# A change to a kernel

A Trainium2 kernel in Tile for eight cores. Each change is traced through the code before it is run; then its result is given, and at the end why.

## The inputs

From the reference program:

~~~python
D_MODEL = 1024
BATCH = 1
SEQ = 256
DEPTH = 2
N_A_LAYERS = max(1, DEPTH // 2)
N_B_LAYERS = DEPTH - N_A_LAYERS
D_RNN = D_MODEL
N_RG_BLOCKS = 8
RG_BW = D_RNN // N_RG_BLOCKS
CONV_WIDTH = 4
RG_C = 8.0
N_HEADS = 8
HEAD_DIM = 128
D_ATTN = N_HEADS * HEAD_DIM
MOBA_BLOCK = 256
MOBA_TOPK = 3
Q_CHUNK = 64
ROPE_THETA = 10000.0
EPS = 1e-6
NEG_INF = -1e30
kernel_name = "hawk_moba_yoco_hybrid"
_drawn_inputs = setup_float32
def setup_float32(seed: int = 0) -> dict:
    key = jax.random.key(0)
    ks = jax.random.split(key, 24)
    f32 = jnp.float32
    nA, nB = N_A_LAYERS, N_B_LAYERS
    def nrm(k, shape, scale):
        return jax.random.normal(k, shape, f32) * scale
    x = jax.random.normal(ks[0], (BATCH, SEQ, D_MODEL), f32)
    a_norm = 1.0 + nrm(ks[1], (nA, D_MODEL), 0.02)
    a_in_w = nrm(ks[2], (nA, D_MODEL, 2 * D_RNN), D_MODEL ** -0.5)
    a_conv_w = nrm(ks[3], (nA, CONV_WIDTH, D_RNN), CONV_WIDTH ** -0.5)
    a_conv_b = nrm(ks[4], (nA, D_RNN), 0.02)
    a_r_w = nrm(ks[5], (nA, N_RG_BLOCKS, RG_BW, RG_BW), RG_BW ** -0.5)
    a_r_b = nrm(ks[6], (nA, D_RNN), 0.02)
    a_i_w = nrm(ks[7], (nA, N_RG_BLOCKS, RG_BW, RG_BW), RG_BW ** -0.5)
    a_i_b = nrm(ks[8], (nA, D_RNN), 0.02)
    a_c = jax.random.uniform(ks[9], (nA, D_RNN), f32, 0.9, 0.999)
    a_base = a_c ** (1.0 / RG_C)
    a_lambda = jnp.log(a_base) - jnp.log1p(-a_base)
    a_out_w = nrm(ks[10], (nA, D_RNN, D_MODEL), D_RNN ** -0.5)
    kv_norm = 1.0 + nrm(ks[11], (D_MODEL,), 0.02)
    kv_w = nrm(ks[12], (D_MODEL, 2 * D_ATTN), D_MODEL ** -0.5)
    k_norm = 1.0 + nrm(ks[13], (HEAD_DIM,), 0.02)
    b_norm = 1.0 + nrm(ks[14], (nB, D_MODEL), 0.02)
    b_in_w = nrm(ks[15], (nB, D_MODEL, 2 * D_ATTN), D_MODEL ** -0.5)
    q_norm = 1.0 + nrm(ks[16], (nB, HEAD_DIM), 0.02)
    b_out_w = nrm(ks[17], (nB, D_ATTN, D_MODEL), D_ATTN ** -0.5)
    return {"x": x, "a_norm": a_norm, "a_in_w": a_in_w, "a_conv_w": a_conv_w, "a_conv_b": a_conv_b,
            "a_r_w": a_r_w, "a_r_b": a_r_b, "a_i_w": a_i_w, "a_i_b": a_i_b, "a_lambda": a_lambda,
            "a_out_w": a_out_w, "kv_norm": kv_norm, "kv_w": kv_w, "k_norm": k_norm,
            "b_norm": b_norm, "b_in_w": b_in_w, "q_norm": q_norm, "b_out_w": b_out_w}
def setup_float32(seed=0):
    import zlib
    import numpy as np
    out = dict(_drawn_inputs(seed))
    spreads = {}
    factors = {'a_norm': 6.02,
     'a_r_b': 8.0,
     'a_i_b': 8.0,
     'kv_norm': 8.0,
     'k_norm': 8.0,
     'b_norm': 8.0,
     'q_norm': 8.0}
    for name, (base, spread) in spreads.items():
        noise = np.random.default_rng([zlib.crc32(name.encode()), seed]).standard_normal(out[name].shape)
        drawn = base * np.exp(spread * noise) if base else spread * noise
        out[name] = __import__('jax').numpy.asarray(drawn.astype(out[name].dtype))
    for name, factor in factors.items():
        out[name] = (out[name] * factor).astype(out[name].dtype)
    return out
def setup_inputs():
    return {k: jnp.asarray(v).astype(jnp.bfloat16) for k, v in setup_float32(0).items()}
~~~

## The kernel

This version passes the check below.

~~~python
import math
import numpy as np
import concourse.bass as bass
from concourse import mybir
BF = mybir.dt.bfloat16
HF = mybir.dt.float16
F32 = mybir.dt.float32
AF = mybir.ActivationFunctionType
ALU = mybir.AluOpType
P = 128
EPS = 1e-6
NEG = -1e30
RG_C = 8.0
TAB = 8.0
SYNC = mybir.DependencyInfo(mybir.DependencyClass.Sync, mybir.DependencyReason.DATA)
def input_shard_spec():
    c = ("core_a", "core_b", "hbm")
    return {
        "a_conv_w": (None, None, c),
        "a_conv_b": (None, c),
        "a_r_w": (None, c, None, None),
        "a_r_b": (None, c),
        "a_i_w": (None, c, None, None),
        "a_i_b": (None, c),
        "a_lambda": (None, c),
        "a_out_w": (None, None, c),
        "b_out_w": (None, None, c),
    }
def rope_table():
    half = 64
    inv = 10000.0 ** (-np.arange(half, dtype=np.float32) / np.float32(half))
    ang = inv[:, None].astype(np.float32) * np.arange(256, dtype=np.float32)[None, :]
    ang = np.concatenate([ang, ang], axis=0)
    return (np.stack([np.cos(ang), np.sin(ang)], axis=1) / TAB).astype(np.float16)
def kernel(tc, ins, outs):
    nc = tc.nc
    tab_d = nc.inline_tensor(rope_table(), name="rope_tab")
    with tc.tile_pool(name="sb", bufs=1) as sb, tc.tile_pool(
        name="ps", bufs=1, space=bass.MemoryType.PSUM
    ) as pp:
        with tc.manual_schedule():
            body(tc, nc, ins, outs[0], tab_d, sb, pp)
def body(tc, nc, ins, out, tab_d, sb, pp):
    def ps(bank, shape, dt=F32):
        return pp.tile(shape, dt, name="ps_" + bank, tag=bank)
    def st(shape, dt, name):
        return sb.tile(shape, dt, name=name)
    V, S, G, PE, SY = nc.vector, nc.scalar, nc.gpsimd, nc.tensor, nc.sync
    x = ins["x"]
    y = [st([P, P], HF, f"y{t}") for t in range(2)]
    yg = [st([P, 8, P], HF, f"yg{t}") for t in range(2)]
    x2b = [st([P, P], HF, f"x2b{t}") for t in range(2)]
    x2g = [st([P, 8, P], HF, f"x2g{t}") for t in range(2)]
    og = [st([P, m], HF, f"og{i}") for i, m in enumerate((P, 64, 64))]
    ogg = [st([P, 8, m], HF, f"ogg{i}") for i, m in enumerate((P, 64, 64))]
    ob = [st([m, P], BF, f"ob{i}") for i, m in enumerate((P, 64, 64))]
    obg = [st([m, 8, P], BF, f"obg{i}") for i, m in enumerate((P, 64, 64))]
    pm = st([P, 2], F32, "pm")
    pmg = st([P, 8, 2], F32, "pmg")
    bufs = yg + x2g + [pmg] + ogg + obg
    xt = [st([P, 1024], BF, f"x{t}") for t in range(2)]
    wA = st([P, 2, 8, P], BF, "wA")
    prmA = st([8, P], BF, "prmA")
    prmT = st([4, P], BF, "prmT")
    prmL = st([1, P], BF, "prmL")
    prmB = st([3, P], BF, "prmB")
    prmC = st([18, P], BF, "prmC")
    rw = st([P, 2, P], BF, "rw")
    wAo = st([P, 8, P], BF, "wAo")
    wBo = st([P, 8, P], BF, "wBo")
    W4r = st([P, 4, 8, P], BF, "W4r")
    W4 = st([P, 4, 8, P], HF, "W4")
    tab = st([P, 2, 256], HF, "tab")
    wa_src = ins["a_in_w"][0].rearrange("(k p) n -> p k n", p=P)
    kv_src = ins["kv_w"].rearrange("(k p) n -> p k n", p=P)
    b_src = ins["b_in_w"][0].rearrange("(k p) n -> p k n", p=P)
    ident = st([P, P], BF, "ident")
    mask = st([P, P], BF, "mask")
    rot = st([P, P], BF, "rot")
    idh = st([P, P], HF, "idh")
    ones = st([P, P], BF, "ones")
    epsb = st([P, 1], F32, "epsb")
    xbn = st([P, 4 + 256], HF, "xbn")
    wrm = st([P, 512], BF, "wrm")
    G.dma_start(prmA[:], ins["a_norm"][0].rearrange("(k p) -> k p", p=P))
    for h in range(2):
        hs_ = slice(512 * h, 512 * h + 512)
        SY.dma_start(xt[0][:, hs_], x[0, 0:P, hs_])
    SY.dma_start(xt[1][:], x[0, P : 2 * P, :])
    S.preload_act_table_set("natural_log_exp_and_others")
    acol = S.partition_id() * P
    for h in range(2):
        ks = slice(4 * h, 4 * h + 4)
        S.dma_start(wA[:, 0, ks], wa_src[:, ks, bass.ds(acol, P)])
    SY.dma_start(prmT[:], ins["a_conv_w"][0])
    col = SY.partition_id() * P
    SY.dma_start(rw[:, 0], ins["a_r_w"][0, 0])
    SY.dma_start(wA[:, 1, 0:4], wa_src[:, 0:4, bass.ds(col + 1024, P)])
    SY.dma_start(rw[:, 1], ins["a_i_w"][0, 0])
    SY.dma_start(wA[:, 1, 4:8], wa_src[:, 4:8, bass.ds(col + 1024, P)])
    SY.dma_start(W4r[:, 0], kv_src[:, :, bass.ds(col, P)])
    SY.dma_start(prmC[0:8], ins["kv_norm"].rearrange("(k p) -> k p", p=P))
    SY.dma_start(prmC[8:16], ins["b_norm"][0].rearrange("(k p) -> k p", p=P))
    SY.dma_start(prmC[16:17], ins["k_norm"][:].unsqueeze(0))
    SY.dma_start(prmC[17:18], ins["q_norm"][:, :])
    SY.dma_start(tab[:], tab_d[:, :, :])
    SY.dma_start(W4r[:, 1], b_src[:, :, bass.ds(col, P)])
    SY.dma_start(wAo[:], ins["a_out_w"][0].rearrange("(k p) n -> p k n", p=P))
    SY.dma_start(W4r[:, 2], b_src[:, :, bass.ds(col + 1024, P)])
    G.memset(ident[:], 0.0)
    G.affine_select(
        ident[:], ident[:], pattern=[[-1, P]], base=0, channel_multiplier=1,
        compare_op=ALU.not_equal, fill=1.0,
    )
    G.dma_start(prmL[:], ins["a_lambda"][:, :])
    for row, nm in enumerate(("a_conv_b", "a_r_b", "a_i_b")):
        G.dma_start(prmB[row : row + 1], ins[nm][:, :])
    G.memset(mask[:], 0.0)
    G.affine_select(
        mask[:], mask[:], pattern=[[-1, P]], base=0, channel_multiplier=1,
        compare_op=ALU.is_ge, fill=NEG,
    )
    identf = st([P, P], F32, "identf")
    V.memset(ones[:], 1.0)
    V.memset(wrm[:], 0.0)
    V.memset(epsb[:], EPS)
    V.memset(xbn[:, 0:4], 0.0)
    V.tensor_copy(idh[:], ident[:])
    V.tensor_copy(identf[:], ident[:])
    wps = ps("h", [P, 512])
    def warm(n, w=512):
        for _ in range(n):
            PE.matmul(wps[:, 0:w], ones[:], wrm[:, 0:w], start=True, stop=True)
    warm(4)
    an = st([P, 8], BF, "an")
    xT = st([P, 8, 2, P], HF, "xT")
    ss = st([P, 3], F32, "ss")
    junk = st([P, 1024], BF, "junk")
    xp = [[ps("bcde"[2 * t + h], [P, 4, P], BF) for h in range(2)] for t in range(2)]
    for k in range(8):
        PE.transpose(xp[0][k // 4][:, k % 4], xt[0][:, k * P : (k + 1) * P], ident[:])
        if k == 3:
            anp = ps("a", [P, 8], BF)
            PE.transpose(anp[:], prmA[:], ident[0:8, 0:8])
    ssb = ps("g", [P, 2, P])
    def bsum(t):
        PE.matmul(
            ssb[:, t], ss[:, t : t + 1].to_broadcast([P, P]), identf[:], start=True, stop=True
        )
    def evac(t, h):
        ks = slice(4 * h, 4 * h + 4)
        V.tensor_tensor(
            xT[:, ks, t], xp[t][h][:], an[:, ks].unsqueeze(2).to_broadcast([P, 4, P]), ALU.mult
        )
    taps = st([P, 4], F32, "taps")
    rwk = st([P, 3, 4, P], HF, "rwk")
    prh = st([P, 1], BF, "prh")
    rib = st([P, 3], F32, "rib")
    gb = st([P, 2], F32, "gb")
    lam = st([P, 1], F32, "lam")
    lr = st([P, 1], F32, "lr")
    sp4 = st([P, 1], F32, "sp4")
    rbc = st([P, 2, P], F32, "rbc")
    def fold_r(g, k, E):
        if E is S:
            S.activation(rwk[:, g, k], rw[:, g], AF.Copy, scale=taps[:, k : k + 1])
        else:
            src = ident if g == 2 else rw[:, g]
            E.tensor_scalar(rwk[:, g, k], src[:], taps[:, k : k + 1], None, ALU.mult)
    V.tensor_copy(an[:], anp[:])
    evac(0, 0)
    S.activation(junk[:, 0:512], xt[0][:, 0:512], AF.Square, accum_out=ss[:, 0:1])
    S.activation(junk[:, 512:1024], xt[0][:, 512:1024], AF.Square, accum_out=ss[:, 2:3])
    S.activation(junk[:], xt[1][:], AF.Square, accum_out=ss[:, 1:2])
    G.tensor_tensor(ss[:, 0:1], ss[:, 0:1], ss[:, 2:3], ALU.add)
    G.memset(rot[:], 0.0)
    for base, fill in ((-64, -1.0), (64, 1.0)):
        G.affine_select(
            rot[:], rot[:], pattern=[[-1, P]], base=base, channel_multiplier=1,
            compare_op=ALU.not_equal, fill=fill,
        )
    for k in range(8):
        PE.transpose(xp[1][k // 4][:, k % 4], xt[1][:, k * P : (k + 1) * P], ident[:])
    prT = ps("f", [P, 10], BF)
    PE.transpose(prT[:, 0:4], prmT[:], ident[0:4, 0:4])
    PE.transpose(prT[:, 4:5], prmL[:], ident[0:1, 0:1])
    evac(0, 1)
    evac(1, 0)
    S.copy(taps[:], prT[:, 0:4])
    S.activation(lam[:], prT[:, 4:5], AF.Abs)
    evac(1, 1)
    for k in range(2):
        fold_r(2, k, G)
    for t in range(2):
        bsum(t)
    S.activation(lam[:], lam[:], AF.Exp, scale=-1.0)
    S.activation(lam[:], lam[:], AF.Ln, bias=1.0)
    S.activation(rbc[:], ssb[:], AF.Ln, scale=1.0 / 1024, bias=epsb[:])
    S.activation(rbc[:], rbc[:], AF.Exp, scale=-0.5)
    S.preload_act_table_set("exp_and_others")
    xb_ps = ps("a", [P, 2, P])
    for k in range(8):
        PE.matmul(xb_ps[:, 0], wA[:, 0, k], xT[:, k, 0], start=k == 0, stop=k == 7)
    PE.transpose(prT[:, 6:9], prmB[:], ident[0:3, 0:3])
    for k in range(8):
        PE.matmul(xb_ps[:, 1], wA[:, 0, k], xT[:, k, 1], start=k == 0, stop=k == 7)
    for k in range(2):
        fold_r(0, k, V)
    V.tensor_scalar(lr[:], prT[:, 4:5], -RG_C / 2, 0.0, ALU.mult, ALU.max)
    V.tensor_copy(prh[:], prT[:, 6:7])
    V.tensor_copy(rib[:], prT[:, 6:9])
    for k in range(2, 4):
        fold_r(0, k, V)
    V.tensor_tensor(
        xbn[:, 4:260].rearrange("p (t f) -> p t f", t=2), xb_ps[:], rbc[:], ALU.mult
    )
    for k in range(2, 4):
        fold_r(1, k, G)
    for k in range(2, 4):
        fold_r(2, k, G)
    g_ps = ps("d", [P, 2, P])
    ri_ps = ps("b", [P, 256])
    ii_ps = ps("c", [P, 256])
    cv_ps = ps("e", [P, 256])
    gb_ps = ps("f", [P, 2])
    for g in range(2):
        PE.matmul(gb_ps[:, g : g + 1], rw[:, g], prh[:], start=True, stop=True)
    for k in range(4):
        PE.matmul(g_ps[:], wA[:, 1, k], xT[:, k], start=k == 0, stop=False)
    for k in range(4):
        PE.matmul(ri_ps[:], rwk[:, 0, k], xbn[:, 1 + k : 257 + k], start=k == 0, stop=k == 3)
    fold_r(1, 0, V)
    V.tensor_tensor(gb[:], gb_ps[:], rib[:, 1:3], ALU.add)
    V.scalar_tensor_tensor(sp4[:], lam[:], RG_C / 2, lr[:], ALU.mult, ALU.add)
    V.tensor_scalar(gb[:], gb[:], 0.5, None, ALU.mult)
    fold_r(1, 1, V)
    for k in range(4):
        PE.matmul(ii_ps[:], rwk[:, 1, k], xbn[:, 1 + k : 257 + k], start=k == 0, stop=k == 3)
    for k in range(4, 8):
        PE.matmul(g_ps[:], wA[:, 1, k], xT[:, k], start=False, stop=k == 7)
    prC = ps("g", [P, 18], BF)
    PE.transpose(prC[:], prmC[:], ident[0:18, 0:18])
    for k in range(4):
        PE.matmul(cv_ps[:], rwk[:, 2, k], xbn[:, 1 + k : 257 + k], start=k == 0, stop=k == 3)
    with tc.collective(
        replica_groups=[list(range(8))], shared_outs=[b[:] for b in bufs], sems=11
    ) as cc:
        def gather(i, dst, src):
            inc = cc.remote_dma_broadcast_einops(
                dst[:], src[:], remote_sem=cc.sems[i], repeat="R p f -> S p R f"
            )
            cc.wait_inc(cc.sems[i], inc, acquire=[dst[:]])
        gn = st([P, 2, P], F32, "gn")
        tr = st([P, 256], F32, "tr")
        a = st([P, 256], F32, "a")
        tl = st([P, 256], F32, "tl")
        w = st([P, 256], F32, "w")
        ti = st([P, 256], F32, "ti")
        tg = st([P, 2, P], F32, "tg")
        bt = st([P, 256], F32, "bt")
        hs = st([P, 256], F32, "hs")
        u = st([P, 256], F32, "u")
        prc = st([P, 18], F32, "prc")
        S.activation(tr[:], ri_ps[:], AF.Tanh, bias=gb[:, 0:1], scale=0.5)
        V.tensor_scalar(u[:], tr[:], 1.0, sp4[:], ALU.add, ALU.mult)
        S.activation(ti[:], ii_ps[:], AF.Tanh, bias=gb[:, 1:2], scale=0.5)
        S.activation(a[:], u[:], AF.Exp, scale=-1.0)
        S.activation(tl[:], u[:], AF.Tanh)
        V.tensor_tensor(gn[:], g_ps[:], rbc[:], ALU.mult)
        V.tensor_copy(prc[:], prC[:])
        S.activation(tg[:], gn[:], AF.Tanh, scale=0.5)
        S.preload_act_table_set("sqrt_and_others")
        V.tensor_tensor(w[:], a[:], a[:], ALU.mult)
        V.tensor_scalar(bt[:], cv_ps[:], rib[:, 0:1], None, ALU.add)
        V.scalar_tensor_tensor(w[:], w[:], 1.0, tl[:], ALU.add, ALU.mult)
        V.scalar_tensor_tensor(bt[:], ti[:], 1.0, bt[:], ALU.add, ALU.mult)
        V.tensor_scalar(prc[:, 17:18], prc[:, 17:18], 1.0 / math.sqrt(P), None, ALU.mult)
        V.scalar_tensor_tensor(gn[:], tg[:], 1.0, gn[:], ALU.add, ALU.mult)
        for t in range(2):
            tt = slice(t * P, (t + 1) * P)
            S.activation(w[:, tt], w[:, tt], AF.Sqrt, scale=1.0 / 16)
        S.preload_act_table_set("natural_log_exp_and_others")
        def foldv(z, k, c0):
            V.tensor_scalar(W4[:, z, k], W4r[:, z, k], prc[:, c0 + k : c0 + k + 1], None, ALU.mult)
        def foldg(z, k, c0):
            G.tensor_scalar(W4[:, z, k], W4r[:, z, k], prc[:, c0 + k : c0 + k + 1], None, ALU.mult)
        def folds(z, k, c0):
            S.activation(W4[:, z, k], W4r[:, z, k], AF.Copy, scale=prc[:, c0 + k : c0 + k + 1])
        for k in range(8):
            foldg(0, k, 0)
        warm(8)
        pcol = PE.partition_id() * P
        x2p = [ps("eg"[t], [P, P]) for t in range(2)]
        for t in range(2):
            PE.matmul(x2p[t][:], xt[t][:, bass.ds(pcol, P)], ident[:], start=True, stop=False)
        warm(8)
        halves = [slice(t * P, (t + 1) * P) for t in range(2)]
        for tt in halves:
            V.tensor_tensor(bt[:, tt], bt[:, tt], w[:, tt], ALU.mult)
        for t, tt in enumerate(halves):
            V.tensor_tensor_scan(
                hs[:, tt], a[:, tt], bt[:, tt],
                0.0 if t == 0 else hs[:, t * P - 1 : t * P], ALU.mult, ALU.add,
            )
            yi = V.tensor_tensor(y[t][:], hs[:, tt], gn[:, t], ALU.mult)
            gather(t, yg[t], y[t])
        d = SY.dma_start(W4r[:, 3, 0:4], kv_src[:, 0:4, bass.ds(col + 1024, P)])
        tc.add_manual_dep(d.ins, yi.ins.name, SYNC, reason="send first")
        CG = st([P, 2, 256], F32, "CG")
        SG = st([P, 2, 256], F32, "SG")
        for z in range(2):
            for T, c in ((CG, 0), (SG, 1)):
                S.activation(T[:, z], tab[:, c], AF.Copy, scale=prc[:, 16 + z : 17 + z])
        for k in range(8):
            foldv(1, k, 8)
        for k in range(3):
            foldg(2, k, 8)
        for k in range(3, 5):
            foldv(2, k, 8)
        sqb = [st([P, P], BF, f"sqb{t}") for t in range(2)]
        for t in range(2):
            for k in range(8):
                PE.matmul(x2p[t][:], wAo[:, k], yg[t][:, k], start=False, stop=k == 7)
            xi = S.copy(x2b[t][:], x2p[t][:])
            gather(2 + t, x2g[t], x2b[t])
            V.tensor_tensor(sqb[t][:], x2b[t][:], x2b[t][:], ALU.mult)
            if t == 0:
                for k in range(5, 8):
                    foldv(2, k, 8)
        pm_ps = ps("f", [P, 2])
        for t in range(2):
            PE.matmul(pm_ps[:, t : t + 1], sqb[t][:], ones[:, 0:1], start=True, stop=True)
        V.tensor_copy(pm[:], pm_ps[:])
        gather(10, pmg, pm)
        d = SY.dma_start(W4r[:, 3, 4:8], kv_src[:, 4:8, bass.ds(col + 1024, P)])
        tc.add_manual_dep(d.ins, xi.ins.name, SYNC, reason="send first")
        SY.dma_start(wBo[:], ins["b_out_w"][0].rearrange("(k p) n -> p k n", p=P))
        def pair(shape, dt, nm):
            return [st(shape, dt, f"{nm}{t}") for t in range(2)]
        usq = pair([P, 2, P], BF, "usq")
        t1 = pair([P, 2, P], HF, "t1")
        t2 = pair([P, 2, P], HF, "t2")
        msum = st([P, 2], F32, "msum")
        mes = st([P, 2], BF, "mes")
        rx = st([P, 2], F32, "rx")
        rr = pair([P, 2, P], F32, "rr")
        kqn = pair([P, 2, P], HF, "kqn")
        ve = pair([P, P], HF, "ve")
        gx = pair([P, P], F32, "gx")
        ge = pair([P, P], F32, "ge")
        gs = pair([P, P], F32, "gs")
        mx = pair([P, 1], F32, "mx")
        den = pair([P, 1], F32, "den")
        rd = pair([P, 1], F32, "rd")
        pr = pair([P, 2, P], HF, "pr")
        pT = pair([P, 2, P], HF, "pT")
        ot = pair([P, P], HF, "ot")
        kq = [[None, None], [None, None]]
        un, rp, gp, vp, sc, pp_, op = ([None, None] for _ in range(7))
        oT = [None, None, None]
        def mm_kq(t, z):
            kq[t][z] = ps(('ba', 'gf')[t][z], [P, P])
            for k in range(8):
                PE.matmul(kq[t][z][:], W4[:, z, k], x2g[t][:, k], start=k == 0, stop=k == 7)
        def do_msum():
            V.reduce_sum(msum[:], pmg[:].rearrange("p r t -> p t r"), axis=mybir.AxisListType.X)
        def do_mes():
            V.tensor_scalar(mes[:], msum[:], EPS / 1024, EPS * EPS, ALU.mult, ALU.add)
        def do_rxl():
            S.activation(rx[:], msum[:], AF.Ln, scale=1.0 / 1024, bias=epsb[:])
        def do_rxe():
            S.activation(rx[:], rx[:], AF.Exp, scale=-0.5)
        def do_usq(t, z):
            S.activation(usq[t][:, z], kq[t][z][:], AF.Square)
        def do_t(t, z, dst, T):
            V.tensor_tensor(dst[t][:, z], kq[t][z][:], T[:, z, t * P : (t + 1) * P], ALU.mult)
        def mm_una(t):
            un[t] = ps('bh'[t], [P, 2, P])
            PE.matmul(un[t][:], ones[:], usq[t][:], start=True, stop=False)
        def mm_unb(t):
            PE.matmul(
                un[t][:], mes[:, t : t + 1].to_broadcast([P, P]),
                ident[:].unsqueeze(1).to_broadcast([P, 2, P]), start=False, stop=True,
            )
        def do_rrl(t):
            S.activation(rr[t][:], un[t][:], AF.Ln, scale=1.0 / (P * TAB * TAB))
        def do_rre(t):
            S.activation(rr[t][:], rr[t][:], AF.Exp, scale=-0.5)
        def mm_rpa(t):
            rp[t] = ps('ag'[t], [P, 2, P])
            PE.matmul(rp[t][:], ident[:], t1[t][:], start=True, stop=False)
        def mm_rpb(t):
            PE.matmul(rp[t][:], rot[:], t2[t][:], start=False, stop=True)
        def do_kqn(t):
            V.tensor_tensor(kqn[t][:], rp[t][:], rr[t][:], ALU.mult)
        def mm_g(t):
            gp[t] = ps('eb'[t], [P, P])
            for k in range(8):
                PE.matmul(gp[t][:], x2g[t][:, k], W4[:, 2, k], start=k == 0, stop=k == 7)
        def mm_v(t):
            vp[t] = ps('ge'[t], [P, P])
            for k in range(8):
                PE.matmul(vp[t][:], x2g[t][:, k], W4[:, 3, k], start=k == 0, stop=k == 7)
        def mm_mk(t):
            sc[t] = ps('hf'[t], [P, 2, P])
            PE.matmul(sc[t][:, t], ident[:], mask[:], start=True, stop=False)
        def mm_sc(t):
            PE.matmul(sc[t][:, t], kqn[t][:, 1], kqn[t][:, 0], start=False, stop=True)
            if t:
                PE.matmul(sc[t][:, 0], kqn[t][:, 1], kqn[0][:, 0], start=True, stop=True)
        def do_mx(t):
            V.reduce_max(
                mx[t][:], sc[t][:, 0 : t + 1].rearrange("p j f -> p (j f)"),
                axis=mybir.AxisListType.X, negate=True,
            )
        def do_p(t):
            S.activation(
                pr[t][:, 0 : t + 1], sc[t][:, 0 : t + 1], AF.Exp, bias=mx[t][:], accum_out=den[t][:]
            )
        def do_rd(t):
            V.reciprocal(rd[t][:], den[t][:])
        def mm_pT(t):
            pp_[t] = ps('bg'[t], [P, 2, P], HF)
            for j in range(t + 1):
                PE.transpose(pp_[t][:, j], pr[t][:, j], idh[:])
        def do_pTc(t, E):
            if E is S:
                S.copy(pT[t][:, 0 : t + 1], pp_[t][:, 0 : t + 1])
            else:
                V.tensor_copy(pT[t][:, 0 : t + 1], pp_[t][:, 0 : t + 1])
        def do_gx(t):
            V.tensor_scalar(gx[t][:], gp[t][:], rx[:, t : t + 1], -80.0, ALU.mult, ALU.max)
        def do_ge1(t):
            S.activation(ge[t][:], gx[t][:], AF.Exp, scale=-1.0)
        def do_ge2(t):
            S.activation(ge[t][:], ge[t][:], AF.Ln, bias=1.0)
        def do_ge3(t):
            S.activation(ge[t][:], ge[t][:], AF.Exp, scale=-1.0)
        def do_gs(t):
            V.tensor_tensor(gs[t][:], gx[t][:], ge[t][:], ALU.mult)
        def do_ve(t, E):
            if E is S:
                S.activation(ve[t][:], vp[t][:], AF.Copy, scale=rx[:, t : t + 1])
            else:
                V.tensor_scalar(ve[t][:], vp[t][:], rx[:, t : t + 1], None, ALU.mult)
        def mm_pv(t):
            op[t] = ps('he'[t], [P, P])
            for j in range(t + 1):
                PE.matmul(op[t][:], pT[t][:, j], ve[j][:], start=j == 0, stop=j == t)
        def do_og(t):
            V.scalar_tensor_tensor(ot[t][:], op[t][:], rd[t][:], gs[t][:], ALU.mult, ALU.mult)
        def mm_oT(i):
            t, lo, hi = spans[i]
            oT[i] = ps('ffg'[i], [P, hi - lo], HF)
            PE.transpose(oT[i][:], ot[t][lo:hi, :], idh[lo:hi, lo:hi])
        def do_oc(i, E):
            if E is S:
                S.copy(og[i][:], oT[i][:])
            else:
                V.tensor_copy(og[i][:], oT[i][:])
            gather(4 + i, ogg[i], og[i])
        def warm2(n):
            wp2 = ps('c', [P, 512])
            for _ in range(n):
                PE.matmul(wp2[:], ones[:], wrm[:], start=True, stop=True)
        spans = ((0, 0, P), (1, 0, 64), (1, 64, P))
        mm_kq(0, 0)
        foldv(3, 1, 0)
        folds(3, 0, 0)
        foldg(3, 3, 0)
        folds(3, 2, 0)
        mm_kq(0, 1)
        do_usq(0, 0)
        do_msum()
        mm_kq(1, 1)
        do_mes()
        do_rxl()
        do_t(0, 0, t1, CG)
        do_usq(0, 1)
        do_t(0, 0, t2, SG)
        do_rxe()
        do_t(0, 1, t1, CG)
        mm_kq(1, 0)
        do_t(0, 1, t2, SG)
        do_usq(1, 1)
        do_t(1, 1, t2, SG)
        folds(3, 7, 0)
        foldg(3, 4, 0)
        mm_una(0)
        mm_unb(0)
        do_t(1, 1, t1, CG)
        mm_rpa(0)
        do_usq(1, 0)
        foldv(3, 5, 0)
        mm_rpb(0)
        do_rrl(0)
        do_t(1, 0, t2, SG)
        mm_una(1)
        mm_unb(1)
        do_t(1, 0, t1, CG)
        do_rre(0)
        mm_mk(1)
        mm_g(0)
        foldv(3, 6, 0)
        do_rrl(1)
        do_kqn(0)
        mm_rpa(1)
        do_rre(1)
        mm_rpb(1)
        do_gx(0)
        mm_mk(0)
        mm_sc(0)
        mm_g(1)
        do_kqn(1)
        do_ge1(0)
        do_mx(0)
        do_ge2(0)
        mm_sc(1)
        do_gx(1)
        mm_v(0)
        do_p(0)
        do_mx(1)
        do_ge1(1)
        do_rd(0)
        mm_pT(0)
        do_ge3(0)
        mm_v(1)
        do_ve(0, V)
        do_pTc(0, S)
        do_p(1)
        do_gs(0)
        mm_pv(0)
        do_og(0)
        do_ge2(1)
        mm_pT(1)
        do_ve(1, S)
        do_rd(1)
        mm_oT(0)
        do_ge3(1)
        do_pTc(1, V)
        do_oc(0, S)
        do_gs(1)
        mm_pv(1)
        warm2(2)
        do_og(1)
        mm_oT(1)
        mm_oT(2)
        do_oc(1, S)
        do_oc(2, V)
        fp = [ps('dab'[i], [P, P]) for i in range(3)]
        for i, (t, lo, hi) in enumerate(spans):
            PE.matmul(fp[i][0 : hi - lo], x2b[t][:, lo:hi], idh[:], start=True, stop=False)
        for i, (t, lo, hi) in enumerate(spans):
            m = hi - lo
            for k in range(8):
                PE.matmul(fp[i][0:m], ogg[i][:, k], wBo[:, k], start=False, stop=k == 7)
            oi = S.copy(ob[i][:], fp[i][0:m])
            gather(7 + i, obg[i], ob[i])
        for i, (t, lo, hi) in enumerate(spans):
            d = SY.dma_start(
                out[0, t * P + lo : t * P + hi, :], obg[i][:].rearrange("p k n -> p (k n)")
            )
            if i == 0:
                tc.add_manual_dep(d.ins, oi.ins.name, SYNC, reason="send first")
~~~

## The check

Each version is built for the chip and then run in the instruction-level simulator with its race detector on. The run must end, and the outputs must be finite and agree with the reference within bounds. A version can fail by a data race, a semaphore race, a deadlock, NaN or inf, wrong values, a read of memory that it has not written, or a refusal by the build. The simulator fills memory that was never written with NaN and refuses most reads of bytes that still belong to an earlier tile. Tile gives a tile its slot at its first write; tiles of one tag take their slots in the order in which the code first writes them, while other ready work may be reordered; a deadlock over slots is found when the kernel is built.

## Change 1, to the kernel above

~~~diff
--- before.py
+++ after.py
@@ -47,10 +47,10 @@
         return sb.tile(shape, dt, name=name)
     V, S, G, PE, SY = nc.vector, nc.scalar, nc.gpsimd, nc.tensor, nc.sync
     x = ins["x"]
-    y = [st([P, P], HF, f"y{t}") for t in range(2)]
-    yg = [st([P, 8, P], HF, f"yg{t}") for t in range(2)]
+    y = [st([P, 64], HF, f"y{i}") for i in range(4)]
+    yg = [st([P, 8, 64], HF, f"yg{i}") for i in range(4)]
     x2b = [st([P, P], HF, f"x2b{t}") for t in range(2)]
-    x2g = [st([P, 8, P], HF, f"x2g{t}") for t in range(2)]
+    x2g = [st([P, 2, 8, 64], HF, f"x2g{t}") for t in range(2)]
     og = [st([P, m], HF, f"og{i}") for i, m in enumerate((P, 64, 64))]
     ogg = [st([P, 8, m], HF, f"ogg{i}") for i, m in enumerate((P, 64, 64))]
     ob = [st([m, P], BF, f"ob{i}") for i, m in enumerate((P, 64, 64))]
@@ -107,6 +107,7 @@
     SY.dma_start(W4r[:, 1], b_src[:, :, bass.ds(col, P)])
     SY.dma_start(wAo[:], ins["a_out_w"][0].rearrange("(k p) n -> p k n", p=P))
     SY.dma_start(W4r[:, 2], b_src[:, :, bass.ds(col + 1024, P)])
+    SY.dma_start(W4r[:, 3, 0:2], kv_src[:, 0:2, bass.ds(col + 1024, P)])
     G.memset(ident[:], 0.0)
     G.affine_select(
         ident[:], ident[:], pattern=[[-1, P]], base=0, channel_multiplier=1,
@@ -201,19 +202,17 @@
     xb_ps = ps("a", [P, 2, P])
     for k in range(8):
         PE.matmul(xb_ps[:, 0], wA[:, 0, k], xT[:, k, 0], start=k == 0, stop=k == 7)
-    PE.transpose(prT[:, 6:9], prmB[:], ident[0:3, 0:3])
     for k in range(8):
         PE.matmul(xb_ps[:, 1], wA[:, 0, k], xT[:, k, 1], start=k == 0, stop=k == 7)
-    for k in range(2):
-        fold_r(0, k, V)
-    V.tensor_scalar(lr[:], prT[:, 4:5], -RG_C / 2, 0.0, ALU.mult, ALU.max)
-    V.tensor_copy(prh[:], prT[:, 6:7])
-    V.tensor_copy(rib[:], prT[:, 6:9])
-    for k in range(2, 4):
+    PE.transpose(prT[:, 6:9], prmB[:], ident[0:3, 0:3])
+    for k in range(4):
         fold_r(0, k, V)
     V.tensor_tensor(
         xbn[:, 4:260].rearrange("p (t f) -> p t f", t=2), xb_ps[:], rbc[:], ALU.mult
     )
+    V.tensor_copy(prh[:], prT[:, 6:7])
+    V.tensor_copy(rib[:], prT[:, 6:9])
+    V.tensor_scalar(lr[:], prT[:, 4:5], -RG_C / 2, 0.0, ALU.mult, ALU.max)
     for k in range(2, 4):
         fold_r(1, k, G)
     for k in range(2, 4):
@@ -223,19 +222,19 @@
     ii_ps = ps("c", [P, 256])
     cv_ps = ps("e", [P, 256])
     gb_ps = ps("f", [P, 2])
-    for g in range(2):
-        PE.matmul(gb_ps[:, g : g + 1], rw[:, g], prh[:], start=True, stop=True)
     for k in range(4):
         PE.matmul(g_ps[:], wA[:, 1, k], xT[:, k], start=k == 0, stop=False)
     for k in range(4):
         PE.matmul(ri_ps[:], rwk[:, 0, k], xbn[:, 1 + k : 257 + k], start=k == 0, stop=k == 3)
+    for g in range(2):
+        PE.matmul(gb_ps[:, g : g + 1], rw[:, g], prh[:], start=True, stop=True)
     fold_r(1, 0, V)
     V.tensor_tensor(gb[:], gb_ps[:], rib[:, 1:3], ALU.add)
     V.scalar_tensor_tensor(sp4[:], lam[:], RG_C / 2, lr[:], ALU.mult, ALU.add)
     V.tensor_scalar(gb[:], gb[:], 0.5, None, ALU.mult)
     fold_r(1, 1, V)
-    for k in range(4):
-        PE.matmul(ii_ps[:], rwk[:, 1, k], xbn[:, 1 + k : 257 + k], start=k == 0, stop=k == 3)
+    for k in (2, 3, 0, 1):
+        PE.matmul(ii_ps[:], rwk[:, 1, k], xbn[:, 1 + k : 257 + k], start=k == 2, stop=k == 1)
     for k in range(4, 8):
         PE.matmul(g_ps[:], wA[:, 1, k], xT[:, k], start=False, stop=k == 7)
     prC = ps("g", [P, 18], BF)
@@ -243,13 +242,13 @@
     for k in range(4):
         PE.matmul(cv_ps[:], rwk[:, 2, k], xbn[:, 1 + k : 257 + k], start=k == 0, stop=k == 3)
     with tc.collective(
-        replica_groups=[list(range(8))], shared_outs=[b[:] for b in bufs], sems=11
+        replica_groups=[list(range(8))], shared_outs=[b[:] for b in bufs], sems=15
     ) as cc:
         def gather(i, dst, src):
             inc = cc.remote_dma_broadcast_einops(
-                dst[:], src[:], remote_sem=cc.sems[i], repeat="R p f -> S p R f"
-            )
-            cc.wait_inc(cc.sems[i], inc, acquire=[dst[:]])
+                dst, src, remote_sem=cc.sems[i], repeat="R p f -> S p R f"
+            )
+            cc.wait_inc(cc.sems[i], inc, acquire=[dst])
         gn = st([P, 2, P], F32, "gn")
         tr = st([P, 256], F32, "tr")
         a = st([P, 256], F32, "a")
@@ -290,9 +289,12 @@
             foldg(0, k, 0)
         warm(8)
         pcol = PE.partition_id() * P
-        x2p = [ps("eg"[t], [P, P]) for t in range(2)]
-        for t in range(2):
-            PE.matmul(x2p[t][:], xt[t][:, bass.ds(pcol, P)], ident[:], start=True, stop=False)
+        x2p = [ps("cdeg"[i], [P, 64]) for i in range(4)]
+        for i in range(4):
+            lo = 64 * (i % 2)
+            PE.matmul(
+                x2p[i][:], xt[i // 2][:, bass.ds(pcol, P)], ident[:, lo : lo + 64], start=True, stop=False
+            )
         warm(8)
         halves = [slice(t * P, (t + 1) * P) for t in range(2)]
         for tt in halves:
@@ -302,15 +304,20 @@
                 hs[:, tt], a[:, tt], bt[:, tt],
                 0.0 if t == 0 else hs[:, t * P - 1 : t * P], ALU.mult, ALU.add,
             )
-            yi = V.tensor_tensor(y[t][:], hs[:, tt], gn[:, t], ALU.mult)
-            gather(t, yg[t], y[t])
-        d = SY.dma_start(W4r[:, 3, 0:4], kv_src[:, 0:4, bass.ds(col + 1024, P)])
+            for h in range(2):
+                hh = slice(64 * h, 64 * h + 64)
+                i = 2 * t + h
+                yi = V.tensor_tensor(y[i][:], hs[:, 64 * i : 64 * i + 64], gn[:, t, hh], ALU.mult)
+                gather(i, yg[i][:], y[i][:])
+        d = SY.dma_start(W4r[:, 3, 2:4], kv_src[:, 2:4, bass.ds(col + 1024, P)])
         tc.add_manual_dep(d.ins, yi.ins.name, SYNC, reason="send first")
         CG = st([P, 2, 256], F32, "CG")
         SG = st([P, 2, 256], F32, "SG")
-        for z in range(2):
-            for T, c in ((CG, 0), (SG, 1)):
-                S.activation(T[:, z], tab[:, c], AF.Copy, scale=prc[:, 16 + z : 17 + z])
+        def rope(T, c, z):
+            S.activation(T[:, z], tab[:, c], AF.Copy, scale=prc[:, 16 + z : 17 + z])
+        rope(CG, 0, 0)
+        rope(SG, 1, 0)
+        rope(CG, 0, 1)
         for k in range(8):
             foldv(1, k, 8)
         for k in range(3):
@@ -318,20 +325,24 @@
         for k in range(3, 5):
             foldv(2, k, 8)
         sqb = [st([P, P], BF, f"sqb{t}") for t in range(2)]
-        for t in range(2):
+        for i in range(4):
+            t, h = i // 2, i % 2
+            hh = slice(64 * h, 64 * h + 64)
             for k in range(8):
-                PE.matmul(x2p[t][:], wAo[:, k], yg[t][:, k], start=False, stop=k == 7)
-            xi = S.copy(x2b[t][:], x2p[t][:])
-            gather(2 + t, x2g[t], x2b[t])
-            V.tensor_tensor(sqb[t][:], x2b[t][:], x2b[t][:], ALU.mult)
-            if t == 0:
-                for k in range(5, 8):
-                    foldv(2, k, 8)
+                PE.matmul(x2p[i][:], wAo[:, k], yg[i][:, k], start=False, stop=k == 7)
+            xi = S.copy(x2b[t][:, hh], x2p[i][:])
+            gather(4 + i, x2g[t][:, h], x2b[t][:, hh])
+            if h:
+                V.tensor_tensor(sqb[t][:], x2b[t][:], x2b[t][:], ALU.mult)
+                if t == 0:
+                    for k in range(5, 8):
+                        foldv(2, k, 8)
+        rope(SG, 1, 1)
         pm_ps = ps("f", [P, 2])
         for t in range(2):
             PE.matmul(pm_ps[:, t : t + 1], sqb[t][:], ones[:, 0:1], start=True, stop=True)
         V.tensor_copy(pm[:], pm_ps[:])
-        gather(10, pmg, pm)
+        gather(14, pmg[:], pm[:])
         d = SY.dma_start(W4r[:, 3, 4:8], kv_src[:, 4:8, bass.ds(col + 1024, P)])
         tc.add_manual_dep(d.ins, xi.ins.name, SYNC, reason="send first")
         SY.dma_start(wBo[:], ins["b_out_w"][0].rearrange("(k p) n -> p k n", p=P))
@@ -361,7 +372,7 @@
         def mm_kq(t, z):
             kq[t][z] = ps(('ba', 'gf')[t][z], [P, P])
             for k in range(8):
-                PE.matmul(kq[t][z][:], W4[:, z, k], x2g[t][:, k], start=k == 0, stop=k == 7)
+                PE.matmul(kq[t][z][:], W4[:, z, k], x2g[t][:, :, k], start=k == 0, stop=k == 7)
         def do_msum():
             V.reduce_sum(msum[:], pmg[:].rearrange("p r t -> p t r"), axis=mybir.AxisListType.X)
         def do_mes():
@@ -396,11 +407,11 @@
         def mm_g(t):
             gp[t] = ps('eb'[t], [P, P])
             for k in range(8):
-                PE.matmul(gp[t][:], x2g[t][:, k], W4[:, 2, k], start=k == 0, stop=k == 7)
+                PE.matmul(gp[t][:], x2g[t][:, :, k], W4[:, 2, k], start=k == 0, stop=k == 7)
         def mm_v(t):
             vp[t] = ps('ge'[t], [P, P])
             for k in range(8):
-                PE.matmul(vp[t][:], x2g[t][:, k], W4[:, 3, k], start=k == 0, stop=k == 7)
+                PE.matmul(vp[t][:], x2g[t][:, :, k], W4[:, 3, k], start=k == 0, stop=k == 7)
         def mm_mk(t):
             sc[t] = ps('hf'[t], [P, 2, P])
             PE.matmul(sc[t][:, t], ident[:], mask[:], start=True, stop=False)
@@ -458,7 +469,7 @@
                 S.copy(og[i][:], oT[i][:])
             else:
                 V.tensor_copy(og[i][:], oT[i][:])
-            gather(4 + i, ogg[i], og[i])
+            gather(8 + i, ogg[i][:], og[i][:])
         def warm2(n):
             wp2 = ps('c', [P, 512])
             for _ in range(n):
@@ -555,7 +566,7 @@
             for k in range(8):
                 PE.matmul(fp[i][0:m], ogg[i][:, k], wBo[:, k], start=False, stop=k == 7)
             oi = S.copy(ob[i][:], fp[i][0:m])
-            gather(7 + i, obg[i], ob[i])
+            gather(11 + i, obg[i][:], ob[i][:])
         for i, (t, lo, hi) in enumerate(spans):
             d = SY.dma_start(
                 out[0, t * P + lo : t * P + hi, :], obg[i][:].rearrange("p k n -> p (k n)")
~~~

### Trace

1. Hunks in diff order.
- `y`, `yg`: two tiles each become four, with token width 64; `x2g[t]` becomes `[P, 2, 8, 64]`.
- A `W4r[:, 3, 0:2]` load is added to the SY queue.
- The `prmB` transpose into `prT` (bank f) moves after both `xb_ps` groups; `prh`, `rib` and `lr` move after the `xbn` write.
- The `gb_ps` (f) matmuls move after `ri_ps`; the `ii_ps` (c) order becomes 2, 3, 0, 1.
- `sems` goes from 11 to 15; `gather` takes access patterns instead of tiles.
- `x2p`: two tiles in e, g become four `[P, 64]` tiles in c, d, e, g.
- Four `y` writes and four gathers 0–3; the later load becomes `W4r[:, 3, 2:4]`.
- `rope` replaces the table loop, with `SG[:, 1]` written later.
- The x2 loop runs four trips with gathers 4–7; the `pm` gather uses 14.
- `mm_kq`, `mm_g`, `mm_v` read `x2g[t][:, :, k]`; `og` uses 8–10 and `ob` uses 11–13.

2. Sizes. `y` was 2 × 256 B per partition and is now 4 × 128 B. `yg` was 2 × 2048 B and is now 4 × 1024 B. `x2g` holds 2·8·64·2 = 2048 B, as 8·128·2 did. `bufs = yg + x2g + [pmg] + ogg + obg` now lists 4+2+1+3+3 = 13 tiles, so every new `yg` is a shared output. Growth is nil apart from padding.

3. Does the split load leave a hole in `W4r[:, 3]`? The three loads are 0:2, 2:4 and 4:8, all from `col + 1024`, and `col` is defined above the first. The folds of z=3 use k = 1, 0, 3, 2, 7, 4, 5, 6, all covered. The early load writes fresh bytes. Closed.

4. `prT` after the move. Bank f holds `prT[P, 10]`; PE writes 0:4, then 4:5, then, after `xb_ps`, 6:9. The Trainium skill (PSUM) says a 2-byte transpose writes whole words, pairing an odd last slot with zero. Width 3 at column 6 therefore zeroes column 9, which nobody reads; column 4's partner is column 5, also unread. `lr` reads column 4 after the 6:9 transpose, and a transpose that clears the bank's bits leaves the other data alone. The value is intact.

5. Can V and PE block each other here? V order: `fold_r(0, 0..3)`, `xbn`, `prh`, `rib`, `lr`, `fold_r(1,0)`, `gb`, `sp4`, `gb*0.5`, `fold_r(1,1)`. PE order: `xb_ps`, prmB transpose, `g_ps` 0–3, `ri_ps`, `gb_ps`, `ii_ps`. `xbn` waits on `xb_ps` and `rbc`. `ri_ps` waits on `xbn` and `rwk[:, 0]`, both earlier on V. `gb_ps` takes slot f once `prT` is released; its last readers `prh`, `rib`, `lr` precede V's wait on `gb_ps`. `ii_ps` then waits for `fold_r(1,1)`, which waits for `gb_ps`, issued before `ii_ps`. No cycle.

6. `ii_ps` accumulation: `for k in (2, 3, 0, 1)` with `start=k == 2, stop=k == 1`. The first trip k=2 starts, k=3 and k=0 add, k=1 stops. `rwk[:, 1, 2:4]` comes from G and `rwk[:, 1, 0:2]` from V, all traced before the reads. Each tap keeps its own window `1 + k : 257 + k`. The sum is the same.

7. `x2p` banks. i=0 is c, where the earlier tile `ii_ps` was last read by the `ti` activation. i=1 is d, after `g_ps`, read by `gn`. i=2 is e, after `cv_ps`, read by `bt`. i=3 is g, after `prC`, read by `prc`. All four readers are traced above the `x2p` matmuls, and none needs a later PE instruction. The four open groups sit in four different banks, so one group's `start` cannot clear another's bits, and `warm(8)` writes only h. Closed by `ps("cdeg"[i], [P, 64])`.

8. Later users of those banks. c: `warm2`. d: `fp[0]`. e: `gp[0]`, `vp[1]`, `op[1]`. g: `kq[1][0]`, `rp[1]`, `vp[0]`, `pp_[1]`, `oT[2]`. Each comes after `S.copy(x2b[t][:, hh], x2p[i][:])`, the last read of `x2p[i]`. Slots form no cycle.

9. Values of the residual. `ident[:, lo : lo + 64]` as moving operand gives out[m, n] = xt[i//2][lo+n, pcol+m]. For i=0, 1, 2, 3 the tokens are 0–63, 64–127, 128–191, 192–255. `y[i]` uses `hs[:, 64*i : 64*i+64]` and `gn[:, t, hh]`: i=3 gives hs 192:256 and gn[:, 1, 64:128]. The halves agree with `yg[i]`. The t=1 scan still starts from `hs[:, 127:128]`.

10. Semaphores. y uses 0, 1, 2, 3; x2 uses 4+i = 4..7; og 8, 9, 10; ob 11, 12, 13; pm 14. That is 15 distinct indices below `sems=15`, each with one send and one wait. No increment can satisfy another's wait.

11. The sliced gathers. Destination `x2g[t][:, h]` is `[P, 8, 64]`, contiguous 1024 B per partition at offset 1024·h, and source `x2b[t][:, hh]` is `[P, 64]`. The pattern "R p f -> S p R f" fits with f=64. The second half's `S.copy` writes bytes 128–255 of the row while the first half's send reads 0–127, so they are disjoint. Acquires name `dst`, and the two halves cover the whole tile before `x2g[t][:, :, k]` reads it. Partitions stay in dim 0.

12. Does `sqb[t]` read a half-written `x2b[t]`? It runs only under `if h:`, after the second copy. i=1 gives t=0 and i=3 gives t=1. The pm matmuls follow the loop, and `xi` is the i=3 copy. Closed.

13. `rope`: calls are (CG,0,0), (SG,1,0), (CG,0,1), then (SG,1,1). The first read of `SG[:, 1]` is `do_t(0, 1, t2, SG)`, long after. The late write on S waits only for `tab` and `prc`. Closed.

14. Operand shapes of `x2g[t][:, :, k]`: `[P, 2, 64]`, element offset 64k, outer step 512, inner step 1. As moving operand it streams 128 columns in order h·64+f, which is token order in `kq` `[P, P]`. Is a 2×64 stationary operand legal in `mm_g` and `mm_v`? The Trainium skill (SBUF) gives an operand a start and several step/count pairs, each later dim stepping inside the partition. Offsets reach 512 + 448 + 63 = 1023, inside the row of 1024, and step 512 fits 16 bits. The stationary count is 128, the output's partition count. One thing stays open: the 2-D output `[P, P]` meets a 3-D operand, and the builder's shape test is not printed. Element counts agree at 128, but other multi-dim matmuls here keep equal ranks.

15. Is any ordering of gathers across cores changed? Program order stays y 0–3, x2 4–7, pm 14, og, ob. Each send depends only on earlier waits, so program order is itself a completing run, and every core runs the same order.

16. Weighing. Banks, slots, semaphore counts, token indexing and the split loads all close. The riskiest new access is the strided `x2g[t][:, :, k]` as stationary operand; its in-row offsets up to 1023 and its count of 128 close it for hardware and values. A builder refusal over rank is the remaining possibility. The forecast is that the version passes.

Verdict before the run: it passes the check (chance of passing: 80 in 100).

### Result

The version was refused by the build.

~~~text
AssertionError: matmul: the stationary operand (lhsT) lowers to [[1024, 128], [512, 2], [1, 64]], which must be a [K, M] pattern with exactly one free dimension (got 3 dims including the partition dim); slice or rearrange lhsT so its free dims merge (the compiler back end: "RHS AP can only have one free dimension")
~~~

## Trying a fix

The message gives the stationary operand as `[[1024, 128], [512, 2], [1, 64]]` and allows it one free dimension. The change made `x2g[t]` `[P, 2, 8, 64]`, so a partition row holds 2·8·64 = 1024 elements. `x2g[t][:, :, k]` takes two runs of 64, and they start 8·64 = 512 apart, so they cannot merge. Two functions pass this slice as lhsT: `mm_g`, called first, and `mm_v`, which has the same slip. In `mm_kq` it is the moving operand, which the message does not restrict. The repair must supply one free dimension per stationary load. Splitting each product by token half, into output partitions 64h to 64h+63, does this and keeps the contiguous destinations of the half gathers; a token-major `x2g` would make those destinations strided.

~~~diff
--- before.py
+++ after.py
@@ -408,9 +408,13 @@
             gp[t] = ps('eb'[t], [P, P])
             for k in range(8):
-                PE.matmul(gp[t][:], x2g[t][:, :, k], W4[:, 2, k], start=k == 0, stop=k == 7)
+                PE.matmul(gp[t][0:64], x2g[t][:, 0, k], W4[:, 2, k], start=k == 0, stop=k == 7)
+            for k in range(8):
+                PE.matmul(gp[t][64:P], x2g[t][:, 1, k], W4[:, 2, k], start=k == 0, stop=k == 7)
         def mm_v(t):
             vp[t] = ps('ge'[t], [P, P])
             for k in range(8):
-                PE.matmul(vp[t][:], x2g[t][:, :, k], W4[:, 3, k], start=k == 0, stop=k == 7)
+                PE.matmul(vp[t][0:64], x2g[t][:, 0, k], W4[:, 3, k], start=k == 0, stop=k == 7)
+            for k in range(8):
+                PE.matmul(vp[t][64:P], x2g[t][:, 1, k], W4[:, 3, k], start=k == 0, stop=k == 7)
         def mm_mk(t):
             sc[t] = ps('hf'[t], [P, 2, P])
~~~

Each stationary slice is now `[P, 64]` with one free dimension. Both halves share a bank but lie in different 32-partition quadrants, and the first group stops before the second starts, so neither start flag harms a sum. Space and semaphores stay as they were. The new risk is an output that starts at partition 64, a legal column tile. A hidden fault in the half gathers could still show, but passing is likelier. Chance of passing: 84 in 100.

The patched version passed the check.

The run confirms that one free dimension per stationary slice is enough, for both functions together, and that two groups in separate partition halves of one bank pass; it was not on a chip. The patch cures the fault for the check and adds no order. It costs one more matmul per k: each call of `mm_g` or `mm_v` now issues 16 instead of 8. The half gathers and the rest of the change stay.

## Why change 1 failed

The deciding rule comes from the message: the pattern of lhsT must merge to a single free dimension, whatever its element count. Before the change `x2g` was `[P, 8, P]`, so `x2g[t][:, k]` was one run of 128 elements and met the rule in `mm_g` and `mm_v` alike.

On a chip. The build refuses this version, so no program exists and nothing reaches a chip.

The trace in hindsight. Step 14 went wrong. It asked the right question, "Is a 2×64 stationary operand legal in `mm_g` and `mm_v`?", but answered it from the general operand encoding, several step/count pairs, as though that settled the builder's rule for lhsT. It then moved the doubt to the ranks of output and operand, which is not the rule. Step 16 closed the access with "in-row offsets up to 1023 and its count of 128", neither of which concerns the number of free dimensions.

The printed code gave a warning: the other stationary operands, such as `W4[:, z, k]`, `wAo[:, k]`, `ones[:]` and `rwk[:, 0, k]`, each have one free dimension, while a pattern whose free dimensions do not merge, `ident[:].unsqueeze(1).to_broadcast([P, 2, P])` in `mm_unb`, stands only as a moving operand. Step 14's "other multi-dim matmuls here keep equal ranks" passed over which operand they were. The exact rule is not printed before the run. The patched version passed with the rest of the change in place, so the refusal hid no second fault that the check finds, and the trace's closing of banks, slots and semaphores held in the check.

To carry over. When a layout change splits or adds an axis of a tile, write out the step/count list of every matmul operand cut from it and check that the stationary one merges to a single free dimension; the moving operand's shape does not vouch for it.
